# A change to a kernel

A Trainium2 kernel in raw Bass. Each change is traced through the code before it is run; then its result is given, and at the end why.

## The inputs

From the reference program:

~~~python
D_MODEL = 1024
BATCH = 1
SEQ = 512
DEPTH = 2
N_MIXERS = 2
HEAD_DIM = 64
V_DIM = 2 * HEAD_DIM
N_HEADS = D_MODEL // V_DIM
QK_WIDTH = N_HEADS * 2 * HEAD_DIM
V_WIDTH = N_HEADS * V_DIM
ROT_DIM = HEAD_DIM // 4
ROPE_THETA = 500000.0
Q_BLOCK = 128
CONV_WIDTH = 3
CONV_DIM = D_MODEL
D_FF = 4 * D_MODEL
EPS = 1e-6
N_ATTN = (DEPTH + 1) // 2
N_CONV = DEPTH // 2
N_A_LAYERS = DEPTH // 2
N_B_LAYERS = DEPTH - N_A_LAYERS
DN_ALPHA = (2 * DEPTH) ** 0.25
DN_BETA = (8 * DEPTH) ** -0.25
SSD_EXPAND = 2
SSD_D_INNER = SSD_EXPAND * D_MODEL
SSD_HEAD_DIM = 64
SSD_N_HEADS = SSD_D_INNER // SSD_HEAD_DIM
SSD_N_GROUPS = 8
SSD_HEADS_PER_GROUP = SSD_N_HEADS // SSD_N_GROUPS
SSD_D_STATE = 128
SSD_CONV = 4
SSD_CHUNK = 128
SSD_GN = SSD_N_GROUPS * SSD_D_STATE
SSD_CONV_DIM = SSD_D_INNER + 2 * SSD_GN
SSD_IN_DIM = 2 * SSD_D_INNER + 2 * SSD_GN + SSD_N_HEADS
SSD_DT_MIN = 0.001
SSD_DT_MAX = 0.1
MLA_N_HEADS = D_MODEL // 128
MLA_Q_RANK = 384
MLA_KV_RANK = 256
MLA_NOPE = 128
def setup_inputs(seed=0):
    out = dict(first_inputs(seed))
    for name, value in second_inputs(seed + 1).items():
        if name != "x":
            out[name + "_2"] = value
    return out
def setup_inputs(seed=0):
    import zlib
    import numpy as np
    out = dict(_drawn_inputs(seed))
    spreads = {}
    factors = {'attn_lambda_q2': 8.0,
     'norm_mlp_post': 3.092,
     'ssd_conv_b_2': 8.0,
     'ssd_D_2': 8.0,
     'ssd_norm_g_2': 8.0,
     'kv_norm_g_2': 8.0,
     'kv_up_k_2': 3.083,
     'q_down_proj_2': 2.676,
     'q_norm_g_2': 8.0,
     'q_up_proj_2': 2.731,
     'ffn_conv_b_2': 6.678}
    for name, (base, spread) in spreads.items():
        noise = np.random.default_rng([zlib.crc32(name.encode()), seed]).standard_normal(out[name].shape)
        drawn = base * np.exp(spread * noise) if base else spread * noise
        out[name] = __import__('jax').numpy.asarray(drawn.astype(out[name].dtype))
    for name, factor in factors.items():
        out[name] = (out[name] * factor).astype(out[name].dtype)
    return out
~~~

## The kernel

This version passes the check below. Parts that the changes do not touch are left out, as marked.

~~~python
import math
from contextlib import ExitStack, contextmanager
import numpy as np
import concourse.bass as bass
from concourse import mybir
F32 = mybir.dt.float32
F32R = mybir.dt.float32r
I32 = mybir.dt.int32
ACT = mybir.ActivationFunctionType
ALU = mybir.AluOpType
AX_X = mybir.AxisListType.X
P = 128
T = 512
TB = T // P
D = 1024
DT_ = D // P
# ... lines 17 to 23 left out
HALF_ROT = 8
# ... lines 25 to 37 left out
FFN_HALVES = (10, 12)
# ... lines 39 to 47 left out
    at, n = {}, 0
# ... lines 49 to 52 left out
        at[name] = n
# ... lines 54 to 56 left out
    at, n = {}, 0
    for name, k in (("ident", P), ("ones", P), ("rot2", P), ("causal", P), ("mask", P),
                    ("cos", T), ("sin", T)):
        at[name] = n
# ... lines 61 to 65 left out
        self.first = None
# ... lines 67 to 73 left out
        self.slot, self.k, self.width, self.source, self.use, self.freed = slot, k, width, source, use, freed
# ... lines 75 to 77 left out
def program(nc, a, out, sections=SECTIONS):
    ctx = ExitStack()
    V, NV = vector_columns()
    C, NC = constant_columns()
# ... lines 82 to 84 left out
    acc = sb("acc", [P, DT_, T])
# ... lines 86 to 105 left out
    ln = sb("ln", [P, 16])
    ps = ctx.enter_context(nc.psum_tensor("ps", [P, 8, T], F32))
    ident, ones = con[:, C["ident"]:C["ident"] + P], con[:, C["ones"]:C["ones"] + P]
    rot2 = con[:, C["rot2"]:C["rot2"] + P]
    ident_r, mask_r = cr[:, 0:P], cr[:, P:2 * P]
    causal = con[:, C["causal"]:C["causal"] + P].rearrange("p (a t) -> p a t", a=1).to_broadcast([P, 2, P])
    running = nc.dram_tensor("running", (SSD_H, RUN_W), F32, kind="Internal").ap()
    stat4, rstd4, half4 = sm[:, 0:4], sm[:, 4:8], sm[:, 8:12]
    lam = sm[:, 12:13]
    mx, nm, den, inv = sm[:, 16:24], sm[:, 24:32], sm[:, 32:40], sm[:, 40:48]
    oss, ovar, orstd = sm[:, 48:52], sm[:, 52:56], sm[:, 56:60]
    subg = sm[:, 60:61]
# ... lines 118 to 124 stand in the diff
        landed = [new(f"landed{k}") for k in range(RING)]
        hi_done = new("hi_done")
        lo_done = new("lo_done")
        multiplied = new("multiplied")
        gathered = new("gathered")
        sq_sum = new("sq_sum")
        shifted = new("shifted")
        ln_small = new("ln_small")
# ... lines 133 to 137 left out
        cross_stat = new("cross_stat")
        cross_var = new("cross_var")
        cross_rstd = new("cross_rstd")
        cross_bc = new("cross_bc")
# ... lines 142 to 154 left out
        normed = new("normed")
# ... lines 156 to 367 left out
        st.first = len(slabs)
# ... lines 369 to 379 left out
    def load_slabs(sp, first, end, behind=None):
        for n, slab in enumerate(slabs[first:end], first):
# ... lines 382 to 385 left out
            to = stg[:, slab.slot, 0:slab.k * slab.width].rearrange("p (k c) -> p k c", k=slab.k)
            width = slab.width // len(slab.source)
            for m, source in enumerate(slab.source):
                sp.dma_start(to[:, :, m * width:(m + 1) * width], source).then_inc(s.landed[slab.slot], 16)
            if behind:
                behind(sp, n)
    class Split:
# ... lines 393 to 401 left out
        def lo(self, pool, end):
            while self.lo_next < min(end, len(slabs)):
                slab = slabs[self.lo_next]
                pool.wait_ge(s.hi_done, self.lo_next + 1)
                w = slice(0, slab.k * slab.width)
                pool.tensor_tensor(wl[:, slab.slot, w], stg[:, slab.slot, w], wh[:, slab.slot, w].bitcast(F32),
                                   ALU.subtract).then_inc(s.lo_done, 1)
                self.lo_next += 1
    split = Split()
# ... lines 411 to 424 left out
    def multiply(pe, st, pos, i, po, xh, xl, x0, col0=0, m=P, first=True, last=True, signal=True, ready=None,
# ... lines 426 to 429 left out
        for j in range(j0, k):
# ... lines 431 to 433 left out
            end = product(pe, po, wh[:, slot, c:c + m], wl[:, slot, c:c + m], xh[:, x0 + j, :], xl[:, x0 + j, :],
                          first and j == 0, last and j == k - 1)
        if signal:
            end.then_inc(s.multiplied, 1)
    def multiply_together(pe, st, parts, i, h):
        for pos, _ in parts:
            pe.wait_ge(s.lo_done, st.at(pos, i) + 1)
        for j in range(DT_):
            h.ready(pe, j)
            for pos, po in parts:
                slot, width = slabs[st.at(pos, i)].slot, slabs[st.at(pos, i)].width
                w = slice(j * width, j * width + po.shape[0])
# ... lines 446 to 452 left out
    def tally(name, n):
        tallies[name] = tallies.get(name, 0) + n
        return tallies[name] - n
    class Dense:
        def __init__(self, st, xh, xl, parts, ready, kind, gather=None, from_parts=False, tail=0):
            self.gather, self.from_parts, self.tail = gather, from_parts, tail
            self.shift = gather == "sums"
            self.st, self.xh, self.xl, self.parts, self.ready, self.kind = st, xh, xl, parts, ready, kind
            self.tiles = len(st.slabs) // parts
            self.ring = 4 if tail else min(self.tiles, 4)
            self.bank = 4 if parts > 1 or (self.tiles > 4 and not tail) else 0
            self.full = DT_ - tail
            self.before = acc_before[0]
# ... lines 466 to 472 stand in the diff
        def order(self):
            return [(n, n // self.tiles, n % self.tiles) for n in range(self.full)]
        early, rows, ahead = 0, {}, False
        def part(self, pe, n, end):
            self.rows = dict(self.rows)
# ... lines 478 to 481 left out
            for j in range(j0, end):
                w = slice(j * P, (j + 1) * P)
# ... lines 484 to 486 left out
        def begin(self, count, banks, ahead=False):
# ... lines 488 to 496 left out
        def together(self, pe):
            for n in range(self.early):
                pe.wait_ge(s.lo_done, self.st.at(n, 0) + 1)
            for j in range(DT_):
                self.ready(pe, j)
                for n in range(self.early):
                    slab = slabs[self.st.at(n, 0)]
                    w = slice(j * P, (j + 1) * P)
# ... lines 505 to 532 left out
        def scalar(self, act):
# ... lines 534 to 536 left out
            for n, i, t in self.order():
                hi_after(act, st, (t + 1) * self.parts - 1, i)
                if self.gather == "squares":
                    act.wait_ge(s.acc_done, n + (SEED + self.before + 1))
                    act.wait_ge(s.sq_sum, n + (SEED + self.g0))
                    act.activation(tmp[:, 4 + n % 2, :], tile(acc, n), ACT.Square).then_inc(s.acc_sq, 1)
        def shift_sum(self, pe):
# ... lines 544 to 547 left out
            end.then_inc(s.cross_stat, 1)
        def shift_spread(self, pe):
            pe.wait_ge(s.cross_var, self.v0["cross_var"] + 1)
# ... lines 551 to 553 left out
            end.then_inc(s.cross_bc, 1)
        def shift_mean(self, dve):
            dve.wait_ge(s.cross_stat, self.v0["cross_stat"] + 1)
            dve.tensor_scalar(half_mean, ps[:, self.sum_bank, 0:4], 1.0 / (2 * P), None, ALU.mult)\
                .then_inc(s.cross_var, 1)
            dve.wait_ge(s.cross_bc, self.v0["cross_bc"] + 1)
        def shifts(self):
            return (2, 3, 4, 5, 0, 1, 6, 7) if self.ahead else (2, 0, 1, 3, 4, 5, 6, 7)
        def shift_tile(self, dve, n):
# ... lines 563 to 567 left out
            end.then_inc(s.shifted, 1)
        def wait_shift(self, eng, n):
            eng.wait_ge(s.shifted, self.sh0 + self.shifts().index(n) + 1)
# ... lines 571 to 574 left out
        def shifted_square(self, act, n):
# ... lines 576 to 582 left out
            act.wait_ge(s.sq_sum, SEED + self.g0 + k)
            act.activation(self.square_place(k), acc[:, n, :], ACT.Square).then_inc(s.acc_sq, 1)
        def shifted_sum(self, dve, n):
            k = self.square_order().index(n)
            dve.wait_ge(s.acc_sq, self.sq0 + k + 1)
            dve.wait_ge(s.sq_sum, SEED + self.g0 + k + 1)
            dve.tensor_tensor(gather2, gather2, self.square_place(k), ALU.add).then_inc(s.sq_sum, 1)
        def shifted_out(self, dve, n):
            wait_product(dve, self.st, (n % self.tiles + 1) * self.parts - 1, n // self.tiles)
# ... lines 592 to 594 left out
        def shifted_vector(self, dve):
            dve.memset(gather2, LN_EPS * D / P).then_inc(s.sq_sum, 1)
# ... lines 597 to 635 left out
        def shifted_gpsimd(self, pool):
# ... lines 637 to 648 left out
            pool.wait_ge(s.cross_stat, self.v0["cross_stat"] + 1)
# ... lines 650 to 657 left out
        def evict(self, dve, n, po, cols=slice(0, T)):
# ... lines 659 to 666 left out
        def vector(self, dve):
# ... lines 668 to 670 left out
            if self.gather:
                dve.memset(gather, 0.0).then_inc(s.sq_sum, 1)
            for j, i, t in self.order():
                wait_product(dve, st, (t + 1) * self.parts - 1, i)
# ... lines 675 to 683 left out
                if self.gather:
                    dve.wait_ge(s.acc_sq, j + (self.sq0 + 1))
                    src = tmp[:, 4 + j % 2, :]
                    dve.wait_ge(s.sq_sum, j + (SEED + self.g0 + 1))
                    dve.tensor_tensor(gather, gather, src, ALU.add).then_inc(s.sq_sum, 1)
# ... lines 689 to 696 left out
    class Up:
# ... lines 698 to 713 left out
        ahead, more = 4, 2
        first = 4
# ... lines 716 to 729 left out
        def vector(self, dve):
            for i in loop(dve, self.st.iters):
                for t in range(4):
# ... lines 733 to 736 left out
                    dve.tensor_tensor(tile(bl, 4 * i + t), tmp[:, 2 + t % 2, :],
                                      tile(bh, 4 * i + t).bitcast(F32), ALU.subtract).then_inc(s.hid_lo, 1)
# ... lines 739 to 749 left out
    def half_columns(half):
        return slice(half * T // 2, (half + 1) * T // 2)
    class Reduction:
# ... lines 753 to 755 left out
        def __init__(self, n, width, eps, bank, bank_in=7, squares=None):
# ... lines 757 to 765 left out
        def square(self, act, j, src, to):
            act.wait_ge(s.stat_used, SEED + self.s0 + j - 1)
            act.activation(tmp[:, to, :], src, ACT.Square).then_inc(s.stat_in, 1)
        def stat(self, pe, j):
            pe.wait_ge(s.stat_in, self.q0 + j + 1)
            src = tmp[:, 4 + j % 2, :]
# ... lines 772 to 779 left out
        def gpsimd(self, pool):
            pool.wait_ge(s.var_done, self.r + 1)
            pool.tensor_tensor(rstd4, stat4, half4, ALU.pow).then_inc(s.rstd_done, 1)
        def ready(self, eng):
            eng.wait_ge(s.bc_done, self.r + 1)
    class Deferred:
# ... lines 786 to 791 left out
        def square(self, act, j):
            if j > 1:
                act.wait_ge(s.pre_sum, self.a0 + j - 1)
            act.activation(tmp[:, 4 + j % 2, :], xT[:, j, :], ACT.Square).then_inc(s.pre_sq, 1)
        def add_up(self, pool, j):
# ... lines 797 to 799 left out
            else:
                pool.wait_ge(s.pre_sum, self.a0 + j)
                pool.tensor_tensor(gather, gather, tmp[:, 4 + j % 2, :], ALU.add).then_inc(s.pre_sum, 1)
        def stat(self, pe):
            pe.wait_ge(s.pre_sum, self.a0 + DT_)
# ... lines 805 to 808 left out
        def vector(self, dve):
            dve.wait_ge(s.pre_stat, self.s0 + 1)
            dve.tensor_scalar(r_two, ps[:, 7, 0:4], 1.0 / D, EPS, ALU.mult, ALU.add).then_inc(s.factor_done, 1)
# ... lines 812 to 830 left out
    class PreNorm:
# ... lines 832 to 839 left out
        def scalar(self, act):
# ... lines 841 to 847 left out
            for j in range(DT_):
                act.wait_ge(s.sq_sum, SEED + self.g0 + j)
                act.activation(tmp[:, 4 + j % 2, :], xT[:, j, :], ACT.Square).then_inc(s.acc_sq, 1)
            split.hi(act, 4)
        def vector(self, dve):
            dve.memset(gather, EPS * D / P).then_inc(s.sq_sum, 1)
            dve.wait_ge(s.vec_in, 16)
            for j in range(DT_):
                dve.wait_ge(s.h_hi, self.h + j + 1)
                dve.scalar_tensor_tensor(hl[:, j, :], xT[:, j, :], self.g(j), hh[:, j, :].bitcast(F32), ALU.mult,
                                         ALU.subtract).then_inc(s.h_lo, 1)
            for j in range(DT_):
                dve.wait_ge(s.acc_sq, self.sq0 + j + 1)
                dve.wait_ge(s.sq_sum, SEED + self.g0 + j + 1)
                dve.tensor_tensor(gather, gather, tmp[:, 4 + j % 2, :], ALU.add).then_inc(s.sq_sum, 1)
        def stat(self, pe):
            pe.wait_ge(s.const_r, 2)
            pe.wait_ge(s.sq_sum, SEED + self.g0 + DT_ + 1)
# ... lines 866 to 868 left out
            end.then_inc(s.cross_stat, 1)
        def variance(self, dve):
            dve.wait_ge(s.cross_stat, self.v0["cross_stat"] + 1)
            dve.tensor_scalar(stat4, ps[:, self.BANK, 0:4], 1.0 / D, None, ALU.mult).then_inc(s.cross_var, 1)
        def spread(self, pe):
            pe.wait_ge(s.cross_rstd, self.v0["cross_rstd"] + 1)
            for b in range(TB):
                end = pe.transpose(ps[:, self.BANK, b * P:(b + 1) * P], rstd4[:, b:b + 1].to_broadcast([P, P]), ident)
            end.then_inc(s.cross_bc, 1)
        def tables(self, dve):
            dve.wait_ge(s.cross_bc, self.v0["cross_bc"] + 1)
# ... lines 880 to 884 left out
        def gpsimd(self, pool):
            split.lo(pool, 3)
            pool.wait_ge(s.cross_var, self.v0["cross_var"] + 1)
            pool.tensor_tensor(rstd4, stat4, half4, ALU.pow).then_inc(s.cross_rstd, 1)
        def ready(self, pe, k):
            pe.wait_ge(s.h_lo, self.h + k + 1)
    class Crossing:
        STAT, SPREAD = (5, 9)
# ... lines 893 to 909 left out
        def number(self, half, n):
            return half * len(self.tail) + n - self.tail[0]
        def tail_products(self, pe, half):
            d = self.dense
            st, cols = d.st, half_columns(half)
            for n in self.tail:
# ... lines 916 to 919 left out
                for q in range(d.parts):
# ... lines 921 to 923 left out
                    for j in range(slab.k):
# ... lines 925 to 927 left out
                        if j == slab.k - 1:
                            if half == 1:
                                end.then_inc(s.multiplied, 1)
                            elif q == d.parts - 1:
# ... lines 932 to 934 left out
        def bank_free(self, pe, half, n):
            d = self.dense
            users = [m + 1 for m in range(d.full) if d.bank_of(m) == self.bank[half, n]]
            pe.wait_ge(s.acc_done, SEED + d.before + max(users, default=1))
            if d.shift and d.parts == 1 and not d.ahead:
                for k in range(d.full - 2, d.full):
                    if self.bank[half, n] == 5 + k % 2:
                        pe.wait_ge(s.sq_sum, SEED + d.g0 + k + 2)
        def head_products(self, pe, half):
            parts = self.next.head(pe)
            cols = half_columns(half)
            if half == 0:
                for k, _ in parts:
                    pe.wait_ge(s.lo_done, k + 1)
            first = self.next.first if half == 1 else len(parts)
            for some in (parts[:first], parts[first:]):
                for j in range(DT_ if some else 0):
                    pe.wait_ge(s.h_lo, self.then.h + half * DT_ + j + 1)
                    for k, po in some:
                        slab = slabs[k]
                        w = slice(j * slab.width, j * slab.width + po.shape[0])
# ... lines 956 to 959 left out
                    if some[0] is parts[0]:
                        yield j
                    elif j == 2:
                        self.next.turn_in(pe)
        def tensor(self, pe):
            for _ in self.tail_products(pe, 0):
                pass
# ... lines 967 to 983 stand in the diff
            bank, cols, k = self.bank[half, n], half_columns(half), self.number(half, n)
            act.wait_ge(s.tail_acc, self.e0 + k + 1)
            act.activation(ps[:, bank, cols], acc[:, n, cols], ACT.Square).then_inc(s.acc_sq, 1)
        def scalar(self, act):
            split.hi(act, self.split_at + self.ahead())
# ... lines 989 to 996 left out
            if self.next:
                split.hi(act, self.split_at + self.ahead() + 1)
            for j in range(DT_):
                self.high(act, 1, j)
            if self.next:
                split.hi(act, self.split_at + self.ahead() + self.next.more)
        def ahead(self):
            return self.next.ahead if self.next else 0
        def tail_out(self, dve, half, n):
            d, k = self.dense, self.number(half, n)
            if half == 0:
                dve.wait_ge(s.tail_mm, self.m0 + k + 1)
            else:
                wait_product(dve, d.st, (n % d.tiles + 1) * d.parts - 1, n // d.tiles)
            cols = half_columns(half)
            d.evict(dve, n, ps[:, self.bank[half, n], cols], cols).then_inc(s.tail_acc, 1)
        def tail_sum(self, dve, half, n):
            k, cols = self.number(half, n), half_columns(half)
            dve.wait_ge(s.acc_sq, self.q0 + k + 1)
            dve.wait_ge(s.sq_sum, self.a0 + k)
            room = self.squares[:, cols]
            dve.tensor_tensor(room, room, ps[:, self.bank[half, n], cols], ALU.add).then_inc(s.sq_sum, 1)
        def vector(self, dve):
            for n in self.tail:
# ... lines 1021 to 1032 stand in the diff
                    if half == 0 and j == 0 and self.next:
                        self.first_value(dve)
                    out, total, factor = (1, 2, 5) if self.next else (0, 1, 3)
                    if half == 0 and j == out:
                        for n in self.tail[:-1]:
                            self.tail_sum(dve, 1, n)
                        self.tail_out(dve, 1, DT_ - 1)
                    if half == 0 and j == total:
# ... lines 1041 to 1049 stand in the diff
            pool.wait_ge(s.cross_var, self.v1 + half + 1)
            pool.tensor_tensor(rstd4[:, b], stat4[:, b], half4[:, b], ALU.pow).then_inc(s.cross_rstd, 1)
        def low(self, eng, half, j):
            cols = half_columns(half)
            eng.wait_ge(s.h_hi, self.then.h + half * DT_ + j + 1)
# ... lines 1055 to 1062 stand in the diff
            pool.wait_ge(s.h_lo, self.then.h + 1)
            for j in range(1, DT_):
                self.low(pool, 0, j)
                if j == 3:
                    self.power(pool, 1)
            split.lo(pool, self.split_at + self.ahead() + 1)
            for j in range(DT_):
                self.low(pool, 1, j)
            split.lo(pool, self.split_at + self.ahead() + self.next.more)
        def done(self, eng, j, half=1):
            eng.wait_ge(s.x_new, self.x + half * DT_ + j + 1)
    class SquareCrossing(Crossing):
        squares = gather
        def __init__(self, gain, layer, dense, then, factor=None):
            super().__init__(gain, layer, dense, then())
            self.factor = factor
            self.s1, self.v1, self.b1 = tally("cross_stat", 2), tally("cross_var", 2), tally("cross_bc", 2)
            self.n = tally("norm", 2 * DT_)
        def stat(self, pe, half):
            bank = self.bank[half, DT_ - 1]
            pe.wait_ge(s.sq_sum, self.a0 + self.number(half, DT_ - 1) + 1)
# ... lines 1084 to 1086 left out
            end.then_inc(s.cross_stat, 1)
        def spread(self, pe, half):
            bank = self.bank[half, DT_ - 1]
            pe.wait_ge(s.cross_rstd, self.r0 + half + 1)
            for b in (2 * half, 2 * half + 1):
                end = pe.transpose(ps[:, bank, b * P:(b + 1) * P], rstd4[:, b:b + 1].to_broadcast([P, P]), ident)
            end.then_inc(s.cross_bc, 1)
        def source(self, j):
            return acc[:, j, :] if self.then.gain else xT[:, j, :]
        def high(self, act, half, j):
            cols = half_columns(half)
# ... lines 1098 to 1109 left out
        def first_low(self, dve):
# ... lines 1111 to 1113 left out
            cols = half_columns(0)
            dve.wait_ge(s.h_hi, self.then.h + 1)
            dve.scalar_tensor_tensor(hl[:, 0, cols], xT[:, 0, cols], v(self.then.gain, self.then.layer * DT_),
                                     hh[:, 0, cols].bitcast(F32), ALU.mult, ALU.subtract).then_inc(s.h_lo, 1)
        def variance(self, dve, half):
            dve.wait_ge(s.cross_stat, self.s1 + half + 1)
            b = slice(2 * half, 2 * half + 2)
            sums = ps[:, self.bank[half, DT_ - 1], half * T // 2 + 2 * half:half * T // 2 + 2 * half + 2]
            if self.factor:
                self.factor.wait_factor(dve)
                dve.scalar_tensor_tensor(stat4[:, b], sums, 1.0 / D, r_four[:, b], ALU.mult,
                                         ALU.add).then_inc(s.cross_var, 1)
            else:
                dve.tensor_scalar(stat4[:, b], sums, 1.0 / D, EPS, ALU.mult, ALU.add).then_inc(s.cross_var, 1)
        def first(self, dve, half, j):
            cols = half_columns(half)
            if j == 0:
                dve.wait_ge(s.cross_bc, self.b1 + half + 1)
            room = ps[:, self.scratch, 256 * (j % 2):256 * (j % 2) + 256]
            dve.scalar_tensor_tensor(room, acc[:, j, cols], v(self.gain, self.layer * DT_ + j),
                                     ps[:, self.bank[half, DT_ - 1], cols], ALU.mult, ALU.mult).then_inc(s.normed, 1)
        def second(self, dve, half, j):
            cols, k = half_columns(half), half * DT_ + j
            room = ps[:, self.scratch, 256 * (j % 2):256 * (j % 2) + 256]
            dve.wait_ge(s.normed, self.n + k + 1)
            dve.tensor_tensor(xT[:, j, cols], xT[:, j, cols], room, ALU.add).then_inc(s.x_new, 1)
    class LayerCrossing(Crossing):
        squares = gather2
        def __init__(self, gain, bias, layer, dense, last=False):
# ... lines 1143 to 1149 stand in the diff
            tally("gathered", dense.summed())
            self.h = 0 if last else self.then.h
        def bank_free(self, pe, half, n):
            super().bank_free(pe, half, n)
            if self.dense.parts == 1 and (half, n) == (1, DT_ - 1):
                pe.wait_ge(s.shifted, self.dense.sh0 + DT_)
        def stat(self, pe, half):
# ... lines 1157 to 1162 stand in the diff
                if src is gather2:
                    pe.wait_ge(s.sq_sum, self.a0 + self.number(half, DT_ - 1) + 1)
                for b in range(2):
                    c = n0 + b * P
# ... lines 1167 to 1189 stand in the diff
                if k == 0:
                    return
            act.activation(xT[:, j, cols], acc[:, j, cols], ACT.Identity, bias=b, scale=g).then_inc(s.x_new, 1)
# ... lines 1193 to 1199 stand in the diff
        def low(self, eng, half, j):
            self.done(eng, j, half)
            super().low(eng, half, j)
        def variance(self, dve, half):
            dve.wait_ge(s.cross_stat, self.s1 + half + 1)
# ... lines 1205 to 1233 stand in the diff
    SCORE = {(c, 3): (c, 0) for c in range(2)} | {(c, 2): (2 + c, 0) for c in range(2)}
    SCORE |= {(c, 0): (2 + c, 384) for c in range(2)} | {(c, 1): (4, 256 * c) for c in range(2)}
    def score_place(h, c, b):
        return (6, 0) if (c, b) == (1, 1) and 0 < h < HEADS - 1 else SCORE[c, b]
    POFF = {0: 0, 1: 128, 2: 384, 3: 768}
    def attended(eng_transpose, src, done):
        for kt in (0, 1, 3, 2):
            bank, off = TRI[kt]
            for b in range(kt, TB):
                end = eng_transpose(ps[:, bank, off + (b - kt) * P:off + (b - kt + 1) * P],
                                    src[:, POFF[b] + kt * P:POFF[b] + (kt + 1) * P], ident)
            if kt != 1:
                end.then_inc(done, 1)
    class DiffAttention:
        V_, Q_, K_, A_ = 8, 9, 10, 11
# ... lines 1249 to 1254 left out
        def score_products(self, pe, h, b, components=(0, 1)):
            for q, k in ((bh, bh), (bh, bl), (bl, bh)):
                for c in components:
                    bank, off = score_place(h, c, b)
                    rows = slice(64 * c, 64 * c + 64)
# ... lines 1260 to 1298 left out
        def rotate(self, sp, h, c):
# ... lines 1300 to 1304 left out
            for base in (0, 64):
                for half in range(2):
                    to, src = (slice(base + x * HALF_ROT, base + (x + 1) * HALF_ROT) for x in (half, 1 - half))
                    sp.dma_start(tmp[to, 3 + c, :], tmp[src, c, :]).then_inc(s.rotated[c], 16)
# ... lines 1309 to 1387 left out
        def v_hi(self, act, h):
            act.wait_ge(s.vt_done, h + 1)
            act.wait_ge(s.cross_rstd, 1)
            for b in range(TB):
                k = slice(b * P, (b + 1) * P)
                act.activation(bh[:, self.V_, k], ps[:, 7, k], ACT.Copy, scale=rstd4[:, b:b + 1]).then_inc(s.v_hi, 1)
# ... lines 1394 to 1449 left out
        def probs_lo(self, dve, h):
            for b in range(3):
                dve.wait_ge(s.at_hi, 3 * h + b + 1)
                w = slice(0, TRI_W[b])
                dve.tensor_tensor(bl[:, self.A_ + b, w], ps[:, b, w], bh[:, self.A_ + b, w].bitcast(F32),
                                  ALU.subtract).then_inc(s.at_lo, 1)
# ... lines 1456 to 1470 left out
        def qk_lo(self, dve, h):
            dve.wait_ge(s.qk_hi, 2 * h + 1)
            dve.tensor_tensor(bl[:, self.Q_, :], tmp[:, 0, :], bh[:, self.Q_, :].bitcast(F32),
                              ALU.subtract).then_inc(s.qk_lo, 1)
            dve.wait_ge(s.qk_hi, 2 * h + 2)
            dve.tensor_tensor(bl[:, self.K_, :], tmp[:, 1, :], bh[:, self.K_, :].bitcast(F32),
                              ALU.subtract).then_inc(s.qk_lo, 1)
        def v_low(self, dve, h):
            dve.wait_ge(s.v_hi, TB * h + TB)
            for b in range(TB):
                k = slice(b * P, (b + 1) * P)
                dve.scalar_tensor_tensor(bl[:, self.V_, k], ps[:, 7, k], rstd4[:, b:b + 1],
                                         bh[:, self.V_, k].bitcast(F32), ALU.mult, ALU.subtract).then_inc(s.v_lo, 1)
        def out_lo(self, dve, h):
            dve.wait_ge(s.ot_hi, h + 1)
            dve.scalar_tensor_tensor(tile(bl, h), ps[:, 7, :], subg, tile(bh, h).bitcast(F32),
                                     ALU.mult, ALU.subtract).then_inc(s.ot_lo, 1)
# ... lines 1488 to 1523 left out
    class ShortConv:
# ... lines 1525 to 1542 left out
        ahead, more = 4, 2
        first = 3
# ... lines 1545 to 1584 left out
        def vector(self, dve):
# ... lines 1586 to 1588 left out
            for i in loop(dve, 4):
                for u in range(2):
# ... lines 1591 to 1609 left out
                    dve.tensor_tensor(tile(bl, 2 * i + u), t0, tile(bh, 2 * i + u).bitcast(F32),
                                      ALU.subtract).then_inc(s.hid_lo, 1)
# ... lines 1612 to 1614 left out
    class GatedUp:
# ... lines 1616 to 1622 left out
        ahead, more = 4, 2
        first = 4
# ... lines 1625 to 1648 left out
        def vector(self, dve):
            for i in loop(dve, self.st.iters):
                for u in range(2):
# ... lines 1652 to 1665 left out
                    dve.tensor_tensor(tile(bl, 2 * i + u), value, tile(bh, 2 * i + u).bitcast(F32),
                                      ALU.subtract).then_inc(s.hid_lo, 1)
        def gpsimd(self, pool):
            lo_stage(pool, self.st)
    class Latents:
# ... lines 1671 to 1681 left out
        def tensor(self, pe):
# ... lines 1683 to 1690 left out
            number = self.st.at(5, 0)
            slab = slabs[number]
            pe.wait_ge(s.lo_done, number + 1)
# ... lines 1694 to 1702 left out
        def spread(self, pe):
            pe.wait_ge(s.cross_rstd, self.v0["cross_rstd"] + 1)
            for b in range(TB):
                end = pe.transpose(ps[:, 6, b * P:(b + 1) * P], rstd4[:, b:b + 1].to_broadcast([P, P]), ident)
            end.then_inc(s.cross_bc, 1)
        def query_sums(self, pe):
            pe.wait_ge(s.cross_var, self.v0["cross_var"] + 1)
# ... lines 1710 to 1714 left out
        ahead, more = 4, 2
        first = 4
# ... lines 1717 to 1752 left out
        def q_low(self, dve, n, j):
            dve.wait_ge(s.kvq_hi, n)
            dve.scalar_tensor_tensor(hl[:, j, :], ps[:, self.Q_BANK[j], :], v("q_g", j), hh[:, j, :].bitcast(F32),
                                     ALU.mult, ALU.subtract).then_inc(s.kvq_lo, 1)
        def vector(self, dve):
# ... lines 1758 to 1781 left out
            dve.tensor_scalar(stat4, ps[:, 7, 0:4], 1.0 / KV_RANK, EPS, ALU.mult, ALU.add).then_inc(s.cross_var, 1)
# ... lines 1783 to 1785 left out
            dve.wait_ge(s.cross_bc, self.b0 + 1)
# ... lines 1787 to 1791 left out
            for j in range(2):
                dve.wait_ge(s.kvq_hi, 3 + j)
                dve.tensor_tensor(bl[:, self.KV + j, :], acc[:, j, :], bh[:, self.KV + j, :].bitcast(F32),
                                  ALU.subtract).then_inc(s.kvq_lo, 1)
# ... lines 1796 to 1800 left out
            for e in range(2):
                rows = slice(64 * e, 64 * e + 64)
                dve.wait_ge(s.kvq_hi, 6 + e)
                dve.tensor_tensor(hl[rows, 5 + e, :], acc[rows, 2, :], hh[rows, 5 + e, :].bitcast(F32),
                                  ALU.subtract).then_inc(s.kvq_lo, 1)
        def query_variance(self, dve):
            dve.wait_ge(s.stat_used, SEED + self.q.s0 + 3)
            dve.tensor_scalar(ovar, ps[:, 7, 0:4], 1.0 / Q_RANK, EPS, ALU.mult, ALU.add).then_inc(s.cross_var, 1)
        def query_scale(self, dve):
            dve.wait_ge(s.cross_rstd, self.v0["cross_rstd"] + 2)
            dve.tensor_scalar(self.q_scale, orstd, self.scale, None, ALU.mult).then_inc(s.m_scale, 1)
            dve.wait_ge(s.m_scale, 1)
        def gpsimd(self, pool):
            split.lo(pool, self.st.end)
            pool.wait_ge(s.cross_var, self.v0["cross_var"] + 1)
            pool.tensor_tensor(rstd4, stat4, half4, ALU.pow).then_inc(s.cross_rstd, 1)
# ... lines 1817 to 1822 left out
            pool.wait_ge(s.cross_var, self.v0["cross_var"] + 2)
            pool.tensor_tensor(orstd, ovar, half4, ALU.pow).then_inc(s.cross_rstd, 1)
    class LatentAttention:
        QN, QR, KN, A_ = 8, 9, 10, 12
        V_ = (11, 15)
# ... lines 1828 to 1843 left out
        def number(self, kind, n):
            st, pos, i = self.weights(kind, n)
            return st.at(pos, i)
# ... lines 1847 to 1854 left out
        def project_value(self, pe, p):
            if p:
                pe.wait_ge(s.m_rope, 3 * p + 1)
            number = self.number("value", p)
            slab = slabs[number]
            slot, k, width = slab.slot, slab.k, slab.width
            pe.wait_ge(s.lo_done, number + 1)
# ... lines 1862 to 1898 left out
        def tensor(self, pe):
# ... lines 1900 to 1907 left out
            pe.wait_ge(s.cross_var, self.lat.v0["cross_var"] + 2)
# ... lines 1909 to 1967 left out
        def value_views(self):
            for n, bank in enumerate(self.V_BANK):
                for e in range(2):
                    src = ps[:, bank, :].rearrange("p (b e c) -> p b e c", b=2, e=2)[:, :, e, :]
                    to = [x[:, self.V_[e], n * 256:(n + 1) * 256].rearrange("p (b c) -> p b c", b=2) for x in (bh, bl)]
                    yield src, to[0], to[1]
        def v_hi(self, act, p):
            wait_product(act, *self.weights("value", p))
            for src, hi, _ in self.value_views():
                act.activation(hi, src, ACT.Copy).then_inc(s.m_v_hi, 1)
# ... lines 1978 to 2021 left out
        def low(self, dve, h, n, t, src):
            dve.wait_ge(s.m_hi, 2 * h + n + 1)
            dve.tensor_tensor(bl[:, t, :], src, bh[:, t, :].bitcast(F32), ALU.subtract).then_inc(s.m_lo, 1)
        def v_low(self, dve, p):
            for n, (src, hi, lo) in enumerate(self.value_views()):
                dve.wait_ge(s.m_v_hi, 4 * p + 2 * (n // 2) + 2)
                dve.tensor_tensor(lo, src, hi.bitcast(F32), ALU.subtract).then_inc(s.m_v_lo, 1)
# ... lines 2029 to 2034 left out
        def rope_low(self, dve, p):
            dve.wait_ge(s.m_r_hi, p + 1)
            dve.tensor_tensor(bl[:, self.QR, :], tmp[:, 0, :], bh[:, self.QR, :].bitcast(F32),
                              ALU.subtract).then_inc(s.m_r_lo, 1)
        def probs_lo(self, dve, h):
            for b in range(3):
                dve.wait_ge(s.m_at_hi, 3 * h + b + 1)
                w = slice(0, TRI_W[b])
                dve.tensor_tensor(bl[:, self.A_ + b, w], ps[:, b, w], bh[:, self.A_ + b, w].bitcast(F32),
                                  ALU.subtract).then_inc(s.m_at_lo, 1)
        def out_lo(self, dve, h):
            dve.wait_ge(s.m_out_hi, h + 1)
            dve.tensor_tensor(tile(bl, h), ps[:, 3, :], tile(bh, h).bitcast(F32), ALU.subtract).then_inc(s.m_out_lo, 1)
# ... lines 2048 to 2077 left out
    class StepSizes:
# ... lines 2079 to 2082 left out
        ahead, more = 4, 1
        first = 2
# ... lines 2085 to 2158 left out
    class Ssd:
# ... lines 2160 to 2287 left out
        def scaled(self, act, i, n):
            j = i + self.g0
            wait_product(act, self.st, n, i - self.i0)
            if j and n == 0:
                act.wait_ge(s.bc_lo, 2 * j - 1)
            elif j and n == 2:
                act.wait_ge(s.sc_silu, 4 * j - 1)
            elif j:
                act.wait_ge(s.z_silu, 2 * j + (SEED + n // 2 - 1))
            act.activation(tmp[:, 1 + n, :], ps[:, self.bank_of(i, n), :], ACT.Identity, bias=self.conv_col(i, n, 4),
                           scale=self.conv_col(i, n, 3)).then_inc(s.sc_scaled, 1)
# ... lines 2299 to 2643 left out
    for n, section in enumerate(sections):
# ... lines 2645 to 2666 left out
        elif section.startswith("mlp"):
            layer = int(section[-1])
            norm = h
            for half in range(2):
                up, down = st_mlp[layer, half]
                hid = hidden_before[0]
                first = add(Up(up, h, norm=half == 0))
# ... lines 2674 to 2679 left out
        elif section.startswith("ffn"):
            layer = int(section[-1])
            for half in range(2):
                up, down = st_ffn[layer, half]
                hid = hidden_before[0]
                first = add(GatedUp(up, layer, half * FFN_HALVES[0], h))
# ... lines 2686 to 2753 left out
    at, n = vector_columns()
# ... lines 2755 to 2783 left out
    at, n = constant_columns()
# ... lines 2785 to 2801 left out
        for half in range(2):
# ... lines 2803 to 2823 left out
~~~

## The check

Each version is built for the chip and then run in the instruction-level simulator with its race detector on. The run must end, and the outputs must be finite and agree with the reference within bounds. A version can fail by a data race, a semaphore race, a deadlock, NaN or inf, wrong values, a read of memory that it has not written, or a refusal by the build. The simulator fills memory that was never written with NaN and refuses most reads of bytes that still belong to an earlier tile.

## Change 1, to the kernel above

~~~diff
--- before.py
+++ after.py
@@ -118,7 +118,7 @@
     gather, gather2 = cb[:, 2, :], cb[:, 1, :]
     r_two, r_four, r_sum = fac[:, 0:4], fac[:, 4:8], fac[:, 8:12]
     lam2 = sm[:, 61:63]
-    half_mean, shift_left, shift_sq, shift_scaled = (ln[:, 4 * k:4 * k + 4] for k in range(4))
+    half_mean, shift_left, shift_sq = (ln[:, 4 * k:4 * k + 4] for k in range(3))
     def new(name):
         return ctx.enter_context(nc.semaphore(name))
     class s:
@@ -466,7 +466,7 @@
             acc_before[0] += self.full
             if self.shift:
                 self.f0, self.sh0 = next_tally("gathered"), tally("shifted", DT_)
-                self.v0 = {x: tally(x, 3) for x in ("cross_stat", "cross_var", "cross_bc")}
+                self.v0 = {x: tally(x, n) for x, n in (("cross_stat", 3), ("cross_var", 3), ("cross_bc", 5))}
                 self.sum_bank = 3 if parts > 1 else 7
             self.g0 = tally("sq_sum", self.full + 1 + 2 * tail) if gather else 0
             self.sq0 = tally("acc_sq", self.full + 2 * tail) if gather else 0
@@ -967,17 +967,22 @@
             for n, _ in enumerate(self.tail_products(pe, 1)):
                 if n == self.STAT:
                     self.stat(pe, 0)
+                if n == self.STAT + 2:
+                    self.spread_mean(pe, 0)
                 if n == self.SPREAD:
                     self.spread(pe, 0)
             pe.wait_ge(s.acc_done, SEED + self.dense.before + self.dense.full)
             if not self.next:
                 self.stat(pe, 1)
+                self.spread_mean(pe, 1)
                 self.spread(pe, 1)
                 return
             for half in range(2):
                 for j in self.head_products(pe, half):
                     if half == 0 and j == 1:
                         self.stat(pe, 1)
+                    if half == 0 and j == 2:
+                        self.spread_mean(pe, 1)
                     if half == 0 and j == 4:
                         self.spread(pe, 1)
         def tail_square(self, act, half, n):
@@ -1021,12 +1026,14 @@
                 self.tail_out(dve, 0, n)
                 self.tail_sum(dve, 0, n)
             self.variance(dve, 0)
-            self.scaled(dve, 0)
+            for j in range(self.early_firsts):
+                self.first(dve, 0, j)
             for n in self.tail[:-1]:
                 self.tail_out(dve, 1, n)
             for half in range(2):
                 for j in range(DT_):
-                    self.first(dve, half, j)
+                    if half or j >= self.early_firsts:
+                        self.first(dve, half, j)
                     if half == 0 and j == 1 and self.next:
                         self.first_low(dve)
                     self.second(dve, half, j)
@@ -1041,9 +1048,8 @@
                         self.tail_sum(dve, 1, DT_ - 1)
                     if half == 0 and j == factor:
                         self.variance(dve, 1)
-                if half == 0:
-                    self.scaled(dve, 1)
-        def scaled(self, dve, half):
+        early_firsts = 0
+        def spread_mean(self, pe, half):
             pass
         def power(self, pool, half):
             b = slice(2 * half, 2 * half + 2)
@@ -1055,8 +1061,13 @@
             eng.tensor_tensor(hl[:, j, cols], self.source(j)[:, cols], hh[:, j, cols].bitcast(F32),
                               ALU.subtract).then_inc(s.h_lo, 1)
         def gpsimd(self, pool):
-            split.lo(pool, self.split_at + self.ahead())
-            self.power(pool, 0)
+            if self.dense.ahead:
+                split.lo(pool, self.split_at + self.ahead() - 1)
+                self.power(pool, 0)
+                split.lo(pool, self.split_at + self.ahead())
+            else:
+                split.lo(pool, self.split_at + self.ahead())
+                self.power(pool, 0)
             if not self.next:
                 self.power(pool, 1)
                 return
@@ -1143,7 +1154,8 @@
             super().__init__(gain, layer, dense, None if last else Plain())
             self.bias = bias
             self.s1, self.v1, self.b1 = (dense.v0[x] + 1 for x in ("cross_stat", "cross_var", "cross_bc"))
-            self.n, self.l0 = tally("norm", 4 * DT_), tally("ln_small", 6)
+            self.n, self.c0 = tally("norm", 2 * DT_), tally("shifted", 2 * DT_)
+            self.l0 = tally("ln_small", 4)
             self.f1 = dense.f0 + dense.summed()
             if dense.ahead:
                 self.STAT, self.SPREAD = 11, 15
@@ -1157,6 +1169,8 @@
             n0 = half * T // 2
             parts = [(gather, 0)] + [(acc[:, n, :], 0) for n in range(self.dense.summed(), DT_)] + [(gather2, 2)]
             pe.wait_ge(s.gathered, self.f1)
+            if half and self.dense.parts == 1:
+                pe.wait_ge(s.sq_sum, self.a0 + self.number(1, DT_ - 2) + 1)
             for k, (src, to) in enumerate(parts):
                 if k == 1:
                     pe.wait_ge(s.tail_acc, self.e0 + self.number(half, DT_ - 1) + 1)
@@ -1167,23 +1181,31 @@
                     end = pe.matmul(self.sums(half, to + b), src[:, c:c + P], ones[:, 0:1],
                                     start=k == 0 and b == 0, stop=k > len(parts) - 3, skip_group_check=True)
             end.then_inc(s.cross_stat, 1)
+        early_firsts = 2
+        def spread_half(self, pe, half, src, to):
+            for b in range(2):
+                c = 2 * half + b
+                end = pe.transpose(to[:, b * P:(b + 1) * P], src[:, c:c + 1].to_broadcast([P, P]), ident)
+            return end
+        def mean(self, half):
+            bank = self.bank[half, DT_ - 1] if half else 5 if self.dense.parts > 1 else self.bank[0, DT_ - 2]
+            return ps[:, bank, half_columns(1 - half)]
+        def rstd(self, half):
+            return ps[:, self.bank[half, DT_ - 1], half_columns(half)]
+        def spread_mean(self, pe, half):
+            pe.wait_ge(s.ln_small, self.l0 + 2 * half + 1)
+            self.spread_half(pe, half, shift_left, self.mean(half)).then_inc(s.cross_bc, 1)
         def spread(self, pe, half):
-            bank = self.bank[half, DT_ - 1]
-            pe.wait_ge(s.ln_small, self.l0 + 3 * half + 3)
-            for src, at in ((rstd4, half), (shift_scaled, 1 - half)):
-                for b in range(2):
-                    c = 2 * half + b
-                    end = pe.transpose(ps[:, bank, at * T // 2 + b * P:at * T // 2 + (b + 1) * P],
-                                       src[:, c:c + 1].to_broadcast([P, P]), ident)
-            end.then_inc(s.cross_bc, 1)
+            pe.wait_ge(s.cross_rstd, self.r0 + half + 1)
+            self.spread_half(pe, half, rstd4, self.rstd(half)).then_inc(s.cross_bc, 1)
         def sums(self, half, first, count=1):
-            bank, at = 6 if self.dense.parts > 1 else self.bank[0, DT_ - 2] if half else 0, T // 2 + 4 * half + first
+            bank, at = 6 if self.dense.parts > 1 else self.bank[1, DT_ - 2] if half else 0, T // 2 + 4 * half + first
             return ps[:, bank, at:at + count]
         def source(self, j):
             return xT[:, j, :]
         def high(self, act, half, j):
             cols, k = half_columns(half), half * DT_ + j
-            act.wait_ge(s.normed, self.n + 2 * k + 2)
+            act.wait_ge(s.normed, self.n + k + 1)
             g, b = v(self.gain, self.layer * DT_ + j), v(self.bias, self.layer * DT_ + j)
             if self.next:
                 act.activation(hh[:, j, cols], acc[:, j, cols], ACT.Identity, bias=b, scale=g).then_inc(s.h_hi, 1)
@@ -1193,7 +1215,7 @@
         def first_value(self, dve):
             cols = half_columns(0)
             g, b = v(self.gain, self.layer * DT_), v(self.bias, self.layer * DT_)
-            dve.wait_ge(s.normed, self.n + 2)
+            dve.wait_ge(s.normed, self.n + 1)
             dve.tensor_scalar(xT[:, 0, cols], acc[:, 0, cols], g, b, ALU.mult, ALU.add).then_inc(s.x_new, 1)
         def first_low(self, dve):
             self.low(dve, 0, 0)
@@ -1205,29 +1227,24 @@
             b = slice(2 * half, 2 * half + 2)
             dve.tensor_scalar(shift_left[:, b], self.sums(half, 0, 2), 1.0 / D, None, ALU.mult)\
                 .then_inc(s.ln_small, 1)
-            dve.wait_ge(s.ln_small, self.l0 + 3 * half + 1)
+            dve.wait_ge(s.ln_small, self.l0 + 2 * half + 1)
             dve.scalar_tensor_tensor(shift_sq[:, b], self.sums(half, 0, 2), 1.0 / D, shift_left[:, b], ALU.mult,
                                      ALU.mult).then_inc(s.ln_small, 1)
-            dve.wait_ge(s.ln_small, self.l0 + 3 * half + 2)
+            dve.wait_ge(s.ln_small, self.l0 + 2 * half + 2)
             dve.scalar_tensor_tensor(stat4[:, b], self.sums(half, 2, 2), 1.0 / D, shift_sq[:, b], ALU.mult,
                                      ALU.subtract).then_inc(s.cross_var, 1)
-        def scaled(self, dve, half):
-            b = slice(2 * half, 2 * half + 2)
-            dve.wait_ge(s.cross_rstd, self.r0 + half + 1)
-            dve.scalar_tensor_tensor(shift_scaled[:, b], self.sums(half, 0, 2), 1.0 / D, rstd4[:, b], ALU.mult,
-                                     ALU.mult).then_inc(s.ln_small, 1)
         def first(self, dve, half, j):
-            cols = half_columns(half)
             if j == 0:
-                dve.wait_ge(s.cross_bc, self.b1 + half + 1)
-            m = acc[:, j, cols]
-            dve.tensor_tensor(m, m, ps[:, self.bank[half, DT_ - 1], cols], ALU.mult).then_inc(s.normed, 1)
+                dve.wait_ge(s.cross_bc, self.b1 + (4 if half else 1))
+            m = acc[:, j, half_columns(half)]
+            dve.tensor_tensor(m, m, self.mean(half), ALU.subtract).then_inc(s.shifted, 1)
         def second(self, dve, half, j):
-            cols, k = half_columns(half), half * DT_ + j
-            m = acc[:, j, cols]
-            dve.wait_ge(s.normed, self.n + 2 * k + 1)
-            dve.tensor_tensor(m, m, ps[:, self.bank[half, DT_ - 1], half_columns(1 - half)],
-                              ALU.subtract).then_inc(s.normed, 1)
+            k = half * DT_ + j
+            m = acc[:, j, half_columns(half)]
+            if j == 0:
+                dve.wait_ge(s.cross_bc, self.b1 + 2 * half + 2)
+            dve.wait_ge(s.shifted, self.c0 + k + 1)
+            dve.tensor_tensor(m, m, self.rstd(half), ALU.mult).then_inc(s.normed, 1)
     ORDER = (3, 2, 0, 1)
     SCORED = {3: (1, 2), 2: (5, 6), 0: (5, 6), 1: (8, 8)}
     MAXED = {3: 1, 2: 3, 0: 3, 1: 4}
~~~

### Trace

**Step 1. Hunks in order.**
- The `shift_scaled` view of `ln` goes.
- The Dense tally of `cross_bc` grows from 3 to 5.
- PE gains `spread_mean` at `STAT + 2`, after `stat(1)` on the last crossing, and at head j == 2.
- DVE: `scaled` goes; `first(0, j)` for j below `early_firsts` moves before the half-1 `tail_out`.
- Pool: with `dense.ahead`, power(0) runs one slab earlier.
- LayerCrossing tallies change: norm 16, shifted 16, ln_small 4.
- `stat(1)` gains a `sq_sum` wait when parts is 1.
- `mean` and `rstd` get separate PSUM places, and `sums(1)` moves to `bank[1, 6]`.
- `high` and `first_value` use new `normed` counts.
- The arithmetic becomes (x - mean) * rstd.

**Step 2. cross_bc.** The base is `b1 = v0 + 1`, since the Dense's own `shift_spread` makes the first increment. The crossing then increments in PE program order: spread_mean(0) gives b1+1, spread(0) b1+2, spread_mean(1) b1+3, spread(1) b1+4. That is 1 + 4 = 5, the new tally. `first(0,0)` waits b1+1, `second(0,0)` b1+2, `first(1,0)` b1+4, `second(1,0)` b1 + 2 + 2 = b1+4. All agree. Completion order is good too: matmuls complete in program order, so the increment on the last transpose covers both.

**Step 3. ln_small, shifted, normed.** `variance` now increments ln_small twice per half, at l0+2h+1 and l0+2h+2, and waits for those same numbers. The tally is 4. `first` increments `shifted` once per (half, j) in order k = 0..15. The two hoisted calls are k = 0 and 1, and the loop resumes at j = 2, so the order is unbroken. `second(k)` waits c0+k+1: k=0 at c0+1, k=8 at c0+9, k=15 at c0+16. `c0` is taken after the dense's `sh0` tally of 8. `bank_free` waits for sh0+8, which is reached before any crossing increment. `normed` gets one increment per k, `high` waits n+k+1 and `first_value` n+1; the tally is 2*8 = 16. The same-engine read-after-write from first to second has its semaphore.

**Step 4. Could spread_mean(0) block PE for ever?** It waits for l0+1, from `variance(0)`, which waits for `cross_stat` s1+1, issued by PE at n == STAT, two yields earlier. DVE's preceding work is half-0 `tail_out` and `tail_sum`, whose products are complete by then. DVE next waits in first(0,0) for b1+1, which PE posts at STAT+2. In that stretch PE waits for no half-1 `tail_out` in the printed lines. With STAT 11 and SPREAD 15 the new point is 13, before a point that was already reached. No cycle is seen.

**Step 5. Half 1 with a next section.** PE runs stat(1) after j=1, then waits after j=2 for l0+3. DVE reaches that in `variance(1)` at j == 5. Between j=2 and j=5 DVE runs first and second of half 0, needing only b1+2, already posted. The new wait in stat(1), a0+number(1,6)+1, is met by `tail_sum(1, 6)` at DVE j == 1. That sum needs the ACT square of a product already finished. spread(1) after j=4 waits for `cross_rstd` r0+2. Pool posts it after low j=3, which needs h_hi for j=3, hence DVE second(0,3). These all progress.
In the last crossing, the last sum falls at j = 1 and variance(1) at 3. PE waits linearly, and spread(0) was issued before the end of the tail.

**Step 6. Does sums(1) in `bank[1, 6]` destroy live data?** Columns 260 to 263 lie in the right half, where tail product (1,6) and its squares live. `tail_sum(1,6)` is their last reader and leaves sq_sum at a0+number(1,6)+1. The new wait precedes the first matmul of stat(1), with its start flag. ACT's square write came before that sum. The hazard is real, and the added wait closes it. For parts > 1 the place stays bank 6.

**Step 7. Bank conflicts with mean(0).** The PSUM page of the Trainium skill says any two engines on one bank and quadrant at once collide, even in different columns. spread_mean(0) waits only for the first variance operation, so DVE may still read `sums(0)`, in bank 0 or 6. The writes go to `bank[0, 6]` or bank 5. For parts > 1 these differ outright. For parts 1 the map is in omitted lines 893 to 909. The old code wrote sums(1) into `bank[0, 6]` during head products and kept it until scaled(1), so that bank was free of head writes during half 0. Its last earlier reader, tail_sum(0,6), precedes variance(0) on DVE. Bank 5 with parts > 1 cannot be checked: the printed lines do not show whether a half-1 tail product or a head product uses it. This stays the open risk.

**Step 8. The half-1 pair.** mean(1) and rstd(1) share `bank[1, 7]`, in opposite halves. If DVE began first(1,0) at b1+3, it would read while PE wrote rstd. The code waits for b1+4 instead. `sums(1)` is in `bank[1, 6]` or 6, apart from `bank[1, 7]`, while DVE finishes variance(1). rstd(0) goes into `bank[0, 7]` while DVE may run the early firsts against mean(0), which is in a different bank. tail_sum(1,7) has read `bank[1, 7]` before stat(1) completes.

**Step 9. Early in-place writes to acc.** first(0,0) and first(0,1) overwrite acc tiles 0 and 1, left columns. Earlier readers on other engines are the gather on Pool and the squares on ACT. stat(0) waits for `s.gathered` f1 and the last half-0 sq_sum, and DVE waits for its `cross_stat`. stat(1) reads right columns only. No reader is left open.

**Step 10. Pool reordering.** power(0) used to follow lo of all slabs up to split_at+ahead; now it follows one fewer. It waits for cross_var, so the deferred slab must not be needed by PE before stat(0). With a next section that slab is the next section's, first waited for in `head_products`. If an ahead dense were last, ahead() is 0 and slab split_at-1 would be deferred; whether that exists, or is already split by the dense, is not printed. `ahead` appears to serve a dense with a successor.

**Step 11. Operands and values.** The transposes take fp32 [P,1] broadcasts and ident, as the older spread did. Each DVE operation has one PSUM input and one SBUF input, meeting the one-PSUM-input rule. shift_left holds sum/D, a plain mean; (x - mean)*rstd equals the old x*rstd - mean*rstd. rstd4 is guarded by cross_rstd r0+half+1. `shift_scaled` has no remaining printed use.

**Step 12. Weighing.** Counts, data flow and progress all close. The riskiest access is sums(1) in `bank[1, DT_ - 2]`, closed by `pe.wait_ge(s.sq_sum, self.a0 + self.number(1, DT_ - 2) + 1)`. The remainder is bank 5 for parts > 1, whose conflict would be a race, and the unseen Pool case. The forecast is a pass.

Verdict before the run: it passes the check (chance of passing: 82 in 100).

### Result

The version passed the check.

## Why change 1 passed

A near version failed with a data race:

~~~text
PsumBankConflict: PSUM bank conflict (core 0): PE WRITE(ps) and the earlier DVE READ(ps) both use PSUM bank 6, partitions 0-31, and nothing orders them: the earlier instruction is DVE instruction #1286 and engine PE is only synchronized with DVE instructions through #1285.
Prior Instruction I-8482 : DVE TensorTensor wait:S[sq_sum]>=68 out=[dt.float32@cb_set+768:[[1536, 128], [1, 256]]] in=[dt.float32@cb_set+768:[[1536, 128], [1, 256]], dt.float32@ps_set+3328:[[4096, 128], [1, 256]]] op=AluOpType.add  update:S[sq_sum]++1
[cut]
~~~

From that version to this one:

~~~diff
--- before.py
+++ after.py
@@ -1170,4 +1170,6 @@
             parts = [(gather, 0)] + [(acc[:, n, :], 0) for n in range(self.dense.summed(), DT_)] + [(gather2, 2)]
             pe.wait_ge(s.gathered, self.f1)
+            if half and self.dense.parts == 1:
+                pe.wait_ge(s.sq_sum, self.a0 + self.number(1, DT_ - 2) + 1)
             for k, (src, to) in enumerate(parts):
                 if k == 1:
~~~

The place that could most easily have broken is the new home of the half-1 sums. `sums` moves from `self.bank[0, DT_ - 2]` to `self.bank[1, DT_ - 2]`, where `tail_sum(1, 6)` still reads the squares. In `stat(1)` the first matmuls (k == 0) come before the `tail_acc` and `sq_sum` waits inside the loop. The line that orders them is `pe.wait_ge(s.sq_sum, self.a0 + self.number(1, DT_ - 2) + 1)`, the value that this sum leaves.

The near version lacks only that wait. Its message names a DVE add into `cb_set+768`, the right half of `gather2` (512 + 256), reading `ps_set+3328`, which is 6*512 + 256: bank 6, right half. That is a half-1 `tail_sum`, and the PE write is likely the first matmul of `stat(1)`. "Through #1285" fits `second(0, 1)`, known to PE through the `h_lo` wait of head tile 1. `tail_sum` follows it directly as #1286.

The PSUM page makes two engines on one bank and quadrant collide even in different columns, and the message applies the same rule. The earlier kernel was protected by using the other bank.

On a chip. No chip run of this version is shown, and a pass in the simulator leaves that open.

The trace in hindsight. The forecast was right, and Step 6 decided it: same bank, same last reader, same closing wait as the near version's run shows. Step 11 is false in "Each DVE operation has one PSUM input and one SBUF input": the first `tensor_scalar` of `variance` has one PSUM input alone, and that of `first_value` has no PSUM input. The true count is at most one PSUM tensor input each, so its conclusion stands. Step 7's bank map and bank 5 for parts > 1, and Step 10's deferred slab, rested on left-out lines. The pass settles both doubts for the checker. The other recounts hold: 5 `cross_bc`, 4 `ln_small`, 16 `shifted`, 16 `normed`, columns 260 to 263.

To carry over. When small PSUM sums move to another bank, find that bank's last reader on another engine and check that the wait for it stands before the first matmul of the group, not only before a later one.
